# A change to a kernel

A Trainium2 kernel in raw Bass. Each change is traced through the code before it is run; then its result is given, and at the end why.

## The inputs

From the reference program:

~~~python
D_MODEL = 1024
BATCH = 1
SEQ = 512
DEPTH = 1
CTX_LEN = 256
GRID_W = 64
D_MIX = D_MODEL
HEAD_DIM = 64
ATT_HEADS = 8
ATT_KV_HEADS = 2
GQA_GROUP = ATT_HEADS // ATT_KV_HEADS
D_ATT = ATT_HEADS * HEAD_DIM
D_ATT_KV = ATT_KV_HEADS * HEAD_DIM
ATT_SCALE = HEAD_DIM ** -0.5
ROPE_THETA = 10000.0
ROPE_PAIRS = HEAD_DIM // 4
Q_BLOCK = 128
RWKV_HEADS = 8
RWKV_HEAD = 64
D_RWKV = RWKV_HEADS * RWKV_HEAD
D_DECAY_LORA = 64
D_AAA_LORA = 64
D_GATE_LORA = 128
D_RWKV_IN = 3 * D_RWKV + D_DECAY_LORA + D_AAA_LORA + D_GATE_LORA
D_IN = D_ATT + 2 * D_ATT_KV + D_RWKV_IN
ATT_CUTS = (D_ATT, D_ATT + D_ATT_KV, D_ATT + 2 * D_ATT_KV)
RWKV_CUTS = (D_RWKV, 2 * D_RWKV, 3 * D_RWKV, 3 * D_RWKV + D_DECAY_LORA,
             3 * D_RWKV + D_DECAY_LORA + D_AAA_LORA)
N_EXPERTS = 16
CAPACITY_FACTOR = 2
D_EXPERT = D_MODEL
N_MOD = 6
LN_EPS = 1e-5
RMS_EPS = 1e-6
GN_EPS = 64e-5
L2_EPS = 1e-12
ALPHA = (2.0 * DEPTH) ** 0.25
BETA = (8.0 * DEPTH) ** -0.25
DEPTH_2 = 2
N_HEADS_DIL = 6
def setup_inputs(seed=0):
    out = dict(first_inputs(seed))
    for name, value in second_inputs(seed + 1).items():
        if name != "x":
            out[name + "_2"] = value
    return out
def setup_inputs(seed=0):
    import zlib
    import numpy as np
    out = dict(_drawn_inputs(seed))
    spreads = {}
    factors = {'q_gain': 8.0,
     'k_gain': 8.0,
     'decay_up': 8.0,
     'lnx_g': 4.031,
     'lnx_b': 8.0,
     'diff_subln_gain_2': 4.851}
    for name, (base, spread) in spreads.items():
        noise = np.random.default_rng([zlib.crc32(name.encode()), seed]).standard_normal(out[name].shape)
        drawn = base * np.exp(spread * noise) if base else spread * noise
        out[name] = __import__('jax').numpy.asarray(drawn.astype(out[name].dtype))
    for name, factor in factors.items():
        out[name] = (out[name] * factor).astype(out[name].dtype)
    return out
~~~

## The kernel

This version passes the check below. Parts that the changes do not touch are left out, as marked.

~~~python
from contextlib import ExitStack
import math
import numpy as np
import concourse.bass as bass
from concourse import mybir
F32 = mybir.dt.float32
F32R = mybir.dt.float32r
ALU = mybir.AluOpType
ACT = mybir.ActivationFunctionType
AX = mybir.AxisListType
P = 128
D = 1024
KD = D // P
T, TC = 512, 256
NT, NTC = T // P, TC // P
NTA = NT + NTC
NALL = T + TC
HD = 64
NH, NKV = 8, 2
NE, CAP = 16, 64
# ... lines 21 to 29 left out
def constants():
    t = np.arange(P)
    ident = np.eye(P, dtype=np.float32)
# ... lines 33 to 44 left out
    gram = np.concatenate([incl, strict, incl], -1)
# ... lines 46 to 54 left out
    hsel = np.kron(np.eye(2), np.ones((64, 1))).astype(np.float32)
# ... lines 56 to 62 left out
    mult = np.zeros(rel.shape)
# ... lines 64 to 72 left out
    return {"k_ident": ident, "k_cum": cum, "k_gram": gram, "k_lev": lev, "k_ones2": ones2,
            "k_hsel": hsel, "k_rope": rope, "k_slots": slots,
# ... lines 75 to 78 left out
    def past(self, *key):
        lane, n = self.known.get(key, ("pe", 0))
        assert not self.final or key in self.known, key
        return self.sems[lane], n
class Lane:
    def __init__(self, name, engine, sem, marks):
        self.name, self.engine, self.sem, self.marks = name, engine, sem, marks
        self.wait_ge = engine.wait_ge
        self.n = 0
    def did(self, ins, *key):
        self.n += 1
        if key:
            self.marks.now[key] = (self.name, self.n)
# ... lines 92 to 95 left out
def build(nc, a, out, known, final, upto, debug):
    ctx = ExitStack()
    marks = Marks(known, final)
    with ctx:
# ... lines 100 to 115 left out
        banks = ctx.enter_context(nc.psum_tensor("banks", [P, 8, 512], F32))
# ... lines 117 to 151 left out
        past = marks.past
        V, S, TE, G = nc.vector, nc.scalar, nc.tensor, nc.gpsimd
        views = {"final_x": None}
        def program(l_):
# ... lines 156 to 319 left out
            ident = keep.take(P)
# ... lines 321 to 323 left out
            small("const", [(ident, a["k_ident"])])
# ... lines 325 to 397 left out
            def silu_c(l):
                l.did(V.reduce_sum(sel, ident.rearrange("p (a b) -> p b a", b=32), axis=AX.X).then_inc(l.sem, 1))
# ... lines 400 to 412 left out
            products("c_T", [{"have": ("mod", "const"), "by": "act", "read": silu_c_read,
                              "mms": [("t", lambda b: b[:, 0:16], c16[0:16, :], ident[0:16, 0:16])]},
                             {"by": "dve", "read": bcol_read,
                              "mms": [("t", lambda b: b[:, 0:48], rows48[0:48, :], ident[0:48, 0:48])] +
                                     [("t", (lambda b, j=j: b[:, 24 + j:40:2]), rows8[0:8, j::2], ident[0:8, 0:8]) for j in range(2)]}],
                     dve_extra=silu_c, pool_fn=fill_ones)
            class Mods:
# ... lines 420 to 440 left out
                def spread(self, l, i):
# ... lines 442 to 446 left out
                    if n // 2 in (2, 5):
                        for j in range(4):
                            TE.matmul(banks[:, 4 + i % 4, j * P:(j + 1) * P],
                                      ident[0:48, 4 * n + j:4 * n + j + 1].to_broadcast([48, P]), self.brow[0:48, :],
# ... lines 451 to 490 left out
            def transpose_groups(src, dst_of, n_tiles, tile0, nk, col=None, width=P):
                gs = []
                for k in range(nk):
# ... lines 494 to 506 left out
                    gs.append({"by": halves(k), "read": read, "mms": [
                        ("t", (lambda b, i=i: b[:, i * P:(i + 1) * P]), src(tile0 + i)[:, k * P:(k + 1) * P], ident)
# ... lines 509 to 537 left out
            small("qk", [(gain2[:, 0:HD], a["q_gain"].to_broadcast([P, HD])), (gain2[:, HD:2 * HD], a["k_gain"].to_broadcast([P, HD])),
# ... lines 539 to 599 left out
            def h_pe(l):
                l.wait_ge(*smalls["cols"])
                l.wait_ge(*past("end", "norm1", "dve"))
                l.did(TE.transpose(banks[:, 0, 0:34], rows[0:34, :], ident[0:34, 0:34]).then_inc(l.sem, 1), "h", "cols")
                def turn(k):
# ... lines 605 to 609 left out
                    for t in range(NT):
                        ins = TE.transpose(banks[:, 4 + k % 4, t * P:(t + 1) * P], xn[:, t, k * P:(k + 1) * P], ident)
                    l.did(ins.then_inc(l.sem, 1), "h", "turned", k)
                def turn_ctx(c):
                    l.wait_ge(*past("h", "hi", 4 + c))
                    l.wait_ge(*past("h", "full", 4 + c))
                    for j in range(2):
                        for t in range(NTC):
                            ins = TE.transpose(banks[:, 4 + c, (2 * j + t) * P:(2 * j + t + 1) * P],
                                               xn[:, NT + t, (2 * c + j) * P:(2 * c + j + 1) * P], ident)
# ... lines 620 to 632 left out
                for i in range(6):
                    TE.matmul(banks[:, 3, 0:P], ident, ident, start=True, stop=True)
# ... lines 635 to 713 left out
            def attention(name, pairs, width, score, val, dst, scale, bufs, bias=None, lam=None, need=(), mid=None, pool_fn=None,
# ... lines 715 to 764 left out
                            l.did(ins.then_inc(l.sem, 1), name, "S", 2 * k + v)
# ... lines 766 to 771 left out
                def f_pe(l):
                    if not prior:
                        first_scores(l)
                    def unread(k):
                        b, c = tb_of[k, 0]
                        if nset == 1:
                            return
                        if c >= 3:
                            l.wait_ge(*past(name, "T", *by_cnt[c - 3]))
                        elif prior and k == 0:
                            prior["turn"](l)
                        for i in range(3):
                            TE.matmul(banks[:, b, 0:P], ident, ident, start=True, stop=True)
                    def hold(c):
# ... lines 786 to 789 left out
                        TE.matmul(banks[:, 4 + c % 3, :], ident, ident.unsqueeze(1).to_broadcast([P, 4, P]), start=True, stop=True)
                    def turn(k):
                        unread(k)
# ... lines 793 to 796 left out
                        for g in groups(k):
# ... lines 798 to 800 left out
                            for m, (v, j) in enumerate(tiles(k)[4 * g:4 * g + 4]):
                                ins = TE.transpose(banks[:, b, m * P:(m + 1) * P], sb(2 * k + v)[:, j * P:(j + 1) * P], ident)
# ... lines 803 to 818 left out
                    for k in range(N + 2):
# ... lines 820 to 835 left out
                        if 2 <= k <= N:
                            unread(k - 1)
# ... lines 838 to 847 left out
                def f_dve(l):
# ... lines 849 to 865 left out
                                                         op0=ALU.mult, op1=ALU.add).then_inc(l.sem, 1), name, "P", u)
                        else:
                            l.did(V.tensor_scalar(p1, p1, c[:, 4:5], None, ALU.mult).then_inc(l.sem, 1), name, "P", u)
# ... lines 869 to 884 left out
                    for u in range(2 * N + lag):
                        if u < 2 * N:
# ... lines 887 to 896 left out
                            else:
                                v = sb(u).rearrange("p (s n) -> p s n", s=2)[:, :, 0:w]
                                l.did(V.scalar_tensor_tensor(out=v, in0=banks[:, sbank(u, 0):sbank(u, 0) + 2, 0:w], scalar=scale,
                                                             in1=bias(h, t).unsqueeze(1).to_broadcast([P, 2, w]),
# ... lines 901 to 973 left out
            def part_two():
# ... lines 975 to 993 left out
                def qk_dve(l):
# ... lines 995 to 1010 left out
                    for t in range(NT):
                        v = heads10(qkv[:, t, 0:640])
                        l.did(V.tensor_tensor(v, v, rms[:, 0, 10 * t:10 * t + 10].unsqueeze(2).to_broadcast([P, 10, HD]), ALU.mult).then_inc(l.sem, 1))
                    for t in range(NTC):
                        v = heads10(kvc[:, t, 0:128])
                        l.did(V.tensor_tensor(v, v, rms[:, 0, 40 + 2 * t:42 + 2 * t].unsqueeze(2).to_broadcast([P, 2, HD]), ALU.mult).then_inc(l.sem, 1))
                    l.wait_ge(*l.own())
                    l.wait_ge(*smalls["qk"])
                    for t in range(NT):
                        l.did(V.tensor_tensor(heads10(qkv[:, t, 0:512]), heads10(qkv[:, t, 0:512]),
                                              gain2[:, 0:HD].unsqueeze(1).to_broadcast([P, NH, HD]), ALU.mult).then_inc(l.sem, 1))
                        l.did(V.tensor_tensor(heads10(qkv[:, t, 512:640]), heads10(qkv[:, t, 512:640]),
                                              gain2[:, HD:2 * HD].unsqueeze(1).to_broadcast([P, NKV, HD]), ALU.mult).then_inc(l.sem, 1))
                    for t in range(NTC):
                        l.did(V.tensor_tensor(heads10(kvc[:, t, 0:128]), heads10(kvc[:, t, 0:128]),
                                              gain2[:, HD:2 * HD].unsqueeze(1).to_broadcast([P, NKV, HD]), ALU.mult).then_inc(l.sem, 1))
                    l.wait_ge(*l.own())
                    for t in range(NT):
# ... lines 1029 to 1031 left out
                        cs = tab[:, 0].unsqueeze(1).to_broadcast([P, 10, 2, 16])
                        sn = tab[:, 1].unsqueeze(1).to_broadcast([P, 10, 2, 16])
# ... lines 1034 to 1051 left out
                def qk_pool(l):
                    l.did(G.memset(pad2, 0.0).then_inc(l.sem, 1), "pad2_clear")
                    l.did(G.tensor_copy(wide2, sel[:, 0:1].to_broadcast([P, P])).then_inc(l.sem, 1), "wide2")
# ... lines 1055 to 1057 left out
                def turn_qk(first_scores):
                    def f_pe(l):
                        l.wait_ge(*past("roped"))
                        l.wait_ge(*past(md, "part", last - 3))
                        for t in range(NT):
                            ins = TE.transpose(banks[:, 0, t * P:(t + 1) * P], qkv[:, t, 512:640], ident)
                        l.did(ins.then_inc(l.sem, 1), qt, "k_made", 0)
                        l.wait_ge(*past(md, "part", last - 2))
                        for t in range(NTC):
                            ins = TE.transpose(banks[:, 1, t * P:(t + 1) * P], kvc[:, t, 0:P], ident)
                        l.did(ins.then_inc(l.sem, 1), qt, "k_made", 1)
                        for p in range(4):
# ... lines 1070 to 1073 left out
                            for t in range(NT):
                                for e, h in enumerate(PAIRED[p]):
                                    ins = TE.matmul(banks[64 * e:64 * e + 64, q_bank[p], t * P:(t + 1) * P], qkv[:, t, h * HD:(h + 1) * HD], ident,
# ... lines 1077 to 1135 left out
            def part_three():
# ... lines 1137 to 1148 left out
                hsel = low.take(2)
# ... lines 1150 to 1158 left out
                vtm = hole.take(NTA, 4, P)
                home = (0, 2, 3, 1, 4, 5)
                vt = lambda c: vtm[:, home[c]]
# ... lines 1162 to 1164 left out
                bonus = high.take(NT, 8)
# ... lines 1166 to 1194 left out
                sq, rkx = shaped(flat[:, 0:4 * NALL], (4, NALL)), shaped(flat[:, 4 * NALL:4 * NALL + 4 * T], (4, T))
# ... lines 1196 to 1199 left out
                lm = lambda d, i: levm[:, d, i, :].unsqueeze(1).to_broadcast([P, 8, 32])
                one = stats[:, 192:224].unsqueeze(1).to_broadcast([P, 8, 32])
# ... lines 1202 to 1205 left out
                small("rwkv", [(masks, a["k_gram"].rearrange("d p n -> p d n")),
                               (levm, a["k_lev"].rearrange("d p l n -> p d l n")),
                               (cum, a["k_cum"].rearrange("d p n -> p d n")),
                               (ones2, a["k_ones2"]), (hsel, a["k_hsel"]),
                               (w0[:, 0, :], a["decay_w0"][0, 0:1, :].to_broadcast([P, 512])),
                               (w0[:, 1, :], a["decay_w0"][0, 1:2, :].to_broadcast([P, 512])),
# ... lines 1212 to 1216 left out
                def keys_pool(l):
# ... lines 1218 to 1223 left out
                    for j in range(4):
                        l.did(G.tensor_tensor(rkx[:, j, :], sft[:, R + j, 0:T], sft[:, K_ + j, 0:T], ALU.mult).then_inc(l.sem, 1))
                    l.wait_ge(*l.own())
                    for j in range(4):
                        l.did(G.tensor_scalar(rkx[:, j, :], rkx[:, j, :], cols[:, 22 + j:23 + j], None, ALU.mult).then_inc(l.sem, 1), "rkx")
# ... lines 1229 to 1271 left out
                def w_dve(l, n, d):
                    nm, sb_, swb = f"rk{n}", sums_bank(n, d), flat4(sums_mem(n, d))
                    l.wait_ge(*past(nm, "in", d))
                    if n:
                        l.wait_ge(*past(f"rk{n - 1 + d}", "BK1", 1 - d))
                        l.wait_ge(*past(f"rk{n - 1 + d}", "BK0", 1 - d))
# ... lines 1278 to 1282 left out
                def kd_dve(l, n, d):
                    nm = f"rk{n}"
                    l.wait_ge(*past(nm, "th", d))
                    if (n, d) == (1, 1):
                        l.wait_ge(*past("rk0", "BK1", 1))
                    l.did(V.scalar_tensor_tensor(out=BK(n, d, 1), in0=BK(n, d, 0), scalar=-1.0,
                                                 in1=halfk.unsqueeze(2).to_broadcast([P, 4, P]), op0=ALU.add, op1=ALU.mult)
# ... lines 1290 to 1301 left out
                def BK0_dve(l, n, d):
# ... lines 1303 to 1305 left out
                    l.did(V.scalar_tensor_tensor(out=BK(n, d, 0), in0=BK(n, d, 0), scalar=0.5, in1=Em, op0=ALU.mult, op1=ALU.mult)
                          .then_inc(l.sem, 1), nm, "BK0", d)
# ... lines 1308 to 1317 left out
                ro, at, LAST = "rw_open", "attend", 4 * NT - 1
                ctxs = slice(T, NALL)
                x_bank = (4, 5, 6, 7)
# ... lines 1321 to 1327 left out
                def tail_squares(l):
                    l.wait_ge(*past("kk_sq", 3))
                    for c in range(2):
# ... lines 1331 to 1333 left out
                        l.did(ins.then_inc(l.sem, 1), ro, "ctx_squares", c)
                    cum_pe(l, 0, 0)
                def x_squares(l, j):
                    if j < 2:
                        l.wait_ge(*past(ro, "ctx_max", j))
                    elif j == 2:
                        l.wait_ge(*past(at, "T", LAST, 2))
                    else:
                        l.wait_ge(*past(at, "out", 3))
                    ins = TE.matmul(banks[:, x_bank[j], :], ones2, sq[:, j, 0:T], start=True, stop=True)
                    l.did(ins.then_inc(l.sem, 1), ro, "squares", j)
                def x_max(l, j):
                    l.wait_ge(*past(ro, "squares", j))
                    l.did(V.tensor_scalar(sq[:, j, 0:T], banks[:, x_bank[j], :], L2_EPS ** 2, None, ALU.max).then_inc(l.sem, 1), ro, "max", j)
                def over_act(l, ts, ready, name):
                    l.wait_ge(*ready)
                    l.did(S.activation(sq[:, :, ts], sq[:, :, ts], ACT.Ln).then_inc(l.sem, 1))
                    l.wait_ge(*l.own())
                    l.did(S.activation(sq[:, :, ts], sq[:, :, ts], ACT.Exp, scale=-0.5).then_inc(l.sem, 1), ro, name)
                def kkn_scaled(l, ts, ready):
                    l.wait_ge(*ready)
                    l.did(V.tensor_tensor(kkn[:, :, ts], kkn[:, :, ts], sq[:, :, ts], ALU.mult).then_inc(l.sem, 1), "kkn", ts.start)
                def turn_v(l, t):
                    if t >= 2:
                        l.wait_ge(*past(ro, "vtm", t - 2))
                    else:
                        l.wait_ge(*past("core0", "Amf", 1, 1))
                    for j in range(4):
                        ins = TE.transpose(banks[:, t % 2, j * P:(j + 1) * P], sft[:, V_ + j, t * P:(t + 1) * P], ident)
                    l.did(ins.then_inc(l.sem, 1), ro, "turned", t)
# ... lines 1364 to 1377 stand in the diff
                def open_pe(l):
                    x_squares(l, 0)
                    cum_pe(l, 0, 1)
                    x_squares(l, 1)
                    x_squares(l, 2)
                def tail_act(l):
                    l.wait_ge(*past("half"))
                    th_act(l, 0, 0)
                def open_act(l):
                    sw_act(l, 0, 0)
                    th_act(l, 0, 1)
                    sw_act(l, 0, 1)
                    over_act(l, ctxs, past(ro, "ctx_max", 1), "ctx_over")
                    l.wait_ge(*past(at, "pv", LAST))
                    exps_act(l, 0, 0)
                    exps_act(l, 0, 1)
                    attend_out(l)
                def open_dve(l):
                    w_dve(l, 0, 0)
                    w_dve(l, 0, 1)
                    plus_dve(l, 0, 0)
                    for c in range(2):
                        l.wait_ge(*past(ro, "ctx_squares", c))
                        l.did(V.tensor_scalar(sq[:, 2 * c:2 * c + 2, ctxs], banks[:, 4 + c, :].rearrange("p (j n) -> p j n", j=2),
                                              L2_EPS ** 2, None, ALU.max).then_inc(l.sem, 1), ro, "ctx_max", c)
                    plus_dve(l, 0, 1)
                    l.wait_ge(*past(at, "turned", LAST, 2))
                    kd_dve(l, 0, 0)
                    kd_dve(l, 0, 1)
                    x_max(l, 0)
                    x_max(l, 1)
                    kkn_scaled(l, ctxs, past(ro, "ctx_over"))
                    l.wait_ge(*l.own())
                    for d in range(2):
                        bb_dve(l, 0, d)
                        RA0_dve(l, 0, d)
                        BK0_dve(l, 0, d)
                def open_pool(l):
                    l.wait_ge(*past(at, "turned", LAST, 2))
# ... lines 1417 to 1422 stand in the diff
                first_scores_, attend_out = next(attend)
                views["turn_qk"](first_scores_)
                next(attend, None)
                stage("rw_open", fence=False, pe=open_pe, act=open_act, dve=open_dve, pool=open_pool)
                wo = a["w_out"][0].rearrange("(k p) n -> p k n", p=P)
                last_keys = [(f"rk{NTA - 1}", "BK0", 1), (f"rk{NTA - 1}", "cum", 1)]
                small("gate", [(gup, a["gate_up"][0]), (lg, a["lnx_g"].to_broadcast([P, 512])),
                               (lb, a["lnx_b"].to_broadcast([P, 512]))], when=last_keys)
                small("w_out_att", [(wo_att, wo[:, 0:4, :])])
                D_ = lambda n: base.at + n * D
                x1, g1, b1 = region(D_(0), NT, D), region(D_(8), D), region(D_(7), D)
                xrow = lambda t: a["x"][0][t * P:(t + 1) * P, :]
                small("ln1_first", [(g1, a["ln1_g"].to_broadcast([P, D])), (b1, a["ln1_b"].to_broadcast([P, D])),
                                    (x1[:, 2, :], xrow(2))], when=[(f"rk{NTA - 1}", "RA1", 0), (f"rk{NTA - 1}", "RA1", 1)])
                small("w_out_rw", [(wo_rw, wo[:, 4:KD, :])], when=[(f"seq{NTA - 2}", "Y_made", 1)])
                small("ln1_tile1", [(x1[:, 1, :], xrow(1))], when=[("fixed", 1), ("fixed", 2)])
                wt, last = "w_out", {}
                def attended(l, t, hf):
                    for k in range(4):
                        ins = TE.matmul(banks[:, 2 * t + hf, :], mixT[:, k, t * P:(t + 1) * P],
                                        wo_att[:, k, hf * 512:(hf + 1) * 512], start=(k == 0), stop=False)
                    l.did(ins.then_inc(l.sem, 1), wt, "attended", t, hf)
                heads8 = lambda ap: ap.rearrange("p (h n) -> p h n", n=HD)
                over8 = lambda ap: ap.unsqueeze(2).to_broadcast([P, 8, HD])
                gn = "group_norm"
# ... lines 1448 to 1457 left out
                def fixed_pool(l, t):
                    l.did(G.tensor_tensor(heads8(fixed[:, t, :]), vt(t).rearrange("p q (x c) -> p (q x) c", x=2), over8(bonus[:, t, :]),
# ... lines 1460 to 1507 left out
                def step(n):
                    nm, nx, co, m, co_m, sq_m = f"rk{n}", f"rk{n + 1}", f"core{n}", n - 1, f"core{n - 1}", f"seq{n - 1}"
                    more = n < NTA - 1
                    has_y = lambda k, d: order[d][k] < NT
                    own_bank = lambda d, h: (2, 6 if n else 0)[d] + h
                    def step_pe(l):
                        def own_products(d):
                            l.wait_ge(*past(nm, "RA0", d))
                            l.wait_ge(*past(nm, "BK0", d))
                            if n and d == 0:
                                l.wait_ge(*past(nm, "Em", 1))
                            elif n:
                                for dd in range(2):
                                    l.wait_ge(*past(co_m, "XTf", dd))
                            for j in range(4):
                                for h, hs in enumerate(halves64):
                                    ins = TE.matmul(banks[:, own_bank(d, h), j * P:(j + 1) * P], RA(n, d)[hs, j, 0:P], BK(n, d, 0)[hs, j, :],
                                                    start=True, stop=True)
                            l.did(ins.then_inc(l.sem, 1), co, "Am_made", d)
                        def gram(q):
                            d, j = q // 4, q % 4
                            l.wait_ge(*past(nm, "RA1", d))
                            l.wait_ge(*past(nm, "BK1", d))
                            if q:
                                l.wait_ge(*past(co, "Gm", q - 1, 1))
                            elif n:
# ... lines 1534 to 1540 stand in the diff
                                                    RA(n, d)[hs, j, 128 - 128 * e:256], start=True, stop=True)
                            l.did(ins.then_inc(l.sem, 1), co, "gram", q)
                        def level_p(i, d):
                            l.wait_ge(*past(co, "Al", i, d))
                            l.wait_ge(*past(co, "XT", i - 1, d))
                            if i == 1 and n:
                                l.wait_ge(*past(co_m, "BKt", 1))
                            elif i == 1:
                                l.wait_ge(*past(ro, "max", d))
                            for g in range(8 * d, 8 * d + 8):
                                for b in range(4):
                                    ins = TE.matmul(cols_of(lower(d), g)[quad(b)], Al[quad(b), (i - 1) % 2, g, :], XTp[quad(b), g, :],
                                                    start=True, stop=True, tile_position=(32 * b, 32 * b))
                            l.did(ins.then_inc(l.sem, 1), co, "P1_made", i, d)
                        def level_x(i, d):
                            l.wait_ge(*past(co, "P1", i, d))
                            if i == 1:
                                l.wait_ge(*past(co, "Amf", 1, 1))
                                if n == 0:
                                    l.wait_ge(*past(ro, "max", 2 + d))
                            for g in range(8 * d, 8 * d + 8):
                                for b in range(4):
                                    ins = TE.matmul(cols_of(upper(d), g)[quad(b)], packed(P1s, d)[quad(b), g % 8, :], Xp[quad(b), g, :],
                                                    start=True, stop=True, tile_position=(32 * b, 32 * b))
                            l.did(ins.then_inc(l.sem, 1), co, "X_made", i, d)
                        def pair_p(d):
# ... lines 1567 to 1607 left out
                        def turn(d):
                            if d:
                                l.wait_ge(*past(co, "BKt", 0))
                            for c in range(2):
                                for q2 in range(2):
                                    for e in range(2):
                                        ins = TE.transpose(banks[:, 4 + c, (2 * q2 + e) * P:(2 * q2 + e + 1) * P],
                                                           BK(n, d, e)[:, 2 * c + q2, :], ident)
# ... lines 1616 to 1633 left out
                            l.wait_ge(*past(f"core{k}", "XTf", d))
                            l.wait_ge(*past(f"core{k}", "XT_first", d))
                            l.wait_ge(*past(f"seq{k}", "W", d))
                            for q in range(4 * d, 4 * d + 4):
                                for h, hs in enumerate(halves64):
                                    ins = TE.matmul(banks[:, d, js(q)][:, hs], XTf[:, 8 * d + 4 * h + q % 4, :], W_[:, d, q % 4, hs],
                                                    start=True, stop=True)
                            l.did(ins.then_inc(l.sem, 1), f"seq{k}", "U_made", d)
                        def for_y(k, d):
                            if k < 0 or not has_y(k, d):
                                return
                            c = order[d][k]
                            l.wait_ge(*past(f"seq{k}", "U", d))
                            for q in range(4 * d, 4 * d + 4):
                                TE.matmul(banks[:, d, js(q)], RA(k, d)[:, q % 4, P:256], state[:, d, q % 4, :], start=True, stop=False)
                                for h, hs in enumerate(halves64):
                                    o = banks[:, d, js(q)][:, hs]
                                    TE.matmul(o, Gm[:, q, h, 0:P], U_[:, d, q % 4, hs], start=False, stop=False)
                                    ins = TE.matmul(o, Gm[:, q, h, 256:384], vt(c)[:, q % 4, hs], start=False, stop=(h == 1))
                            l.did(ins.then_inc(l.sem, 1), f"seq{k}", "Y_made", d)
                        def for_state(k, d):
                            if k < 0:
                                return
                            l.wait_ge(*past(f"seq{k}", "y" if has_y(k, d) else "U", d))
                            l.wait_ge(*past(f"core{k}", "BKt", 1))
                            for q in range(4 * d, 4 * d + 4):
# ... lines 1660 to 1675 stand in the diff
                        if more:
                            in_pe(l, n + 1, 0)
                        else:
                            gate_pe(l, 1)
                            gate_pe(l, 0)
                        if n == 0:
                            turn_v(l, 0)
                            turn_v(l, 1)
                        level_p(2, 0)
                        level_p(2, 1)
                        for_y(m, 0)
                        level_x(2, 0)
                        for_y(m, 1)
                        level_x(2, 1)
                        if n == 0:
                            turn_v(l, 2)
                            turn_v(l, 3)
                        if more:
                            cum_pe(l, n + 1, 0)
                        else:
                            gate_pe(l, 2)
                        level_p(3, 0)
                        if n == 0:
                            turn_v(l, 4)
                            turn_v(l, 5)
                        for_state(m, 0)
# ... lines 1702 to 1709 stand in the diff
                        else:
                            gate_pe(l, 3)
                        level_x(3, 1)
                        gram(0)
                        level_p(4, 0)
                        if not more:
                            l.wait_ge(*smalls["w_out_att"])
                            l.wait_ge(*past("gtm", 2))
# ... lines 1718 to 1725 stand in the diff
                        else:
                            l.wait_ge(*past("gtm", 3))
# ... lines 1728 to 1736 stand in the diff
                        gram(6)
                        whole_x()
                        if more:
                            turn(0)
                            gram(7)
                            turn(1)
                        else:
                            gram(7)
                            last.update(w=for_w, u=for_u, y=for_y)
                    def step_act(l):
                        def pack(d):
                            l.wait_ge(*past(co, "Am_made", d))
                            for b in (0, 1):
                                o = own_bank(d, 0)
                                l.did(S.activation(packed(Am32, d)[quad(b)].rearrange("p (h j) n -> p h j n", h=2),
                                                   banks[quad(b), o:o + 2, :].rearrange("p h (j n) -> p h j n", j=4)[:, :, :, quad(b)],
                                                   ACT.Copy).then_inc(l.sem, 1), co, "Am32", d)
                        def whole(d):
                            l.wait_ge(*past(co, "Am32_high", d))
                            for h in range(2):
                                l.did(S.activation(Amf[:, d, 4 * h:4 * h + 4, :], four(banks[:, own_bank(d, h), :])[:, :, 32 * d:32 * d + 96],
                                                   ACT.Copy).then_inc(l.sem, 1), co, "Amf", d, h)
                        def p1(i, d):
                            l.wait_ge(*past(co, "P1_made", i, d))
                            l.did(S.activation(packed(P1s, d), of32(lower(d)), ACT.Copy).then_inc(l.sem, 1), co, "P1", i, d)
# ... lines 1762 to 1813 left out
                        if more:
# ... lines 1815 to 1817 left out
                            else:
                                over_act(l, slice(0, T), past(ro, "max", 3), "over")
# ... lines 1820 to 1854 left out
                    def step_dve(l):
# ... lines 1856 to 1862 left out
                        def gm(q):
                            l.wait_ge(*past(co, "gram", q))
# ... lines 1865 to 1903 left out
                        def sum_out(k, d):
# ... lines 1905 to 1909 left out
                            whole_s = (four(banks[:, d, :]), ones2.unsqueeze(1).to_broadcast([P, 4, P]))
                            l.did(V.tensor_tensor(sum_ if k else state[:, d], *whole_s, ALU.mult).then_inc(l.sem, 1), f"seq{k}", "sum", d)
                        def state_out(k, d):
# ... lines 1913 to 1920 left out
                            l.did(V.tensor_tensor(state[:, d], state[:, d], hop[:, d, :].unsqueeze(2).to_broadcast([P, 4, P]),
# ... lines 1922 to 1943 left out
                        y_out(m, 0)
                        add(2, 0)
                        if more:
                            plus_dve(l, n + 1, 0)
                        y_out(m, 1)
                        add(2, 1)
                        if not more:
                            for d in range(2):
                                l.wait_ge(*past(nm, "RA1", d))
                            mean_dve(l, 1)
                        if more:
                            kd_dve(l, n + 1, 0)
                            bb_dve(l, n + 1, 0)
                        if n == 0:
                            vtm_copy(l, 2)
                            vtm_copy(l, 3)
                            kkn_scaled(l, slice(0, T), past(ro, "over"))
                        sum_out(m, 0)
                        state_out(m, 0)
                        sum_out(m, 1)
                        add(3, 0)
                        state_out(m, 1)
                        if n == 0:
                            vtm_copy(l, 4)
                            vtm_copy(l, 5)
# ... lines 1969 to 1976 stand in the diff
                            RA0_dve(l, n + 1, 0)
                        else:
                            mean_dve(l, 2)
                        gm(1)
                        add(4, 0)
                        if more:
                            plus_dve(l, n + 1, 1)
                        else:
                            var_dve(l, 1)
                        gm(2)
                        add(4, 1)
                        if more:
                            kd_dve(l, n + 1, 1)
                        else:
                            var_dve(l, 2)
                        gm(3)
                        if more:
                            bb_dve(l, n + 1, 1)
# ... lines 1995 to 2000 stand in the diff
                        gm(6)
                        if more:
                            BK0_dve(l, n + 1, 1)
                        wholes(0)
                        wholes(1)
                        gm(7)
                        if not more:
                            scaled_dve(l, 1)
                            scaled_dve(l, 2)
                            last.update(y_out=y_out)
                    def step_pool(l):
                        def masked(i, d):
                            if i > 2:
                                l.wait_ge(*past(co, "P1_made", i - 2, d))
                            l.wait_ge(*past(co, "Am32", d))
                            l.wait_ge(*past(co, "Am32_high", d))
                            l.did(G.tensor_tensor(Al[:, (i - 1) % 2, 8 * d:8 * d + 8, :], packed(Am32, d), lm(d, i), ALU.mult)
                                  .then_inc(l.sem, 1), co, "Al", i, d)
                        for i in LEVELS:
                            for d in range(2):
                                masked(i, d)
                        if more:
                            BK1_pool(l, n + 1, 0)
                            RA1_pool(l, n + 1, 0)
                        else:
# ... lines 2026 to 2048 left out
                views.update(ytm=ytm, vtm=vtm, bonus=bonus)
# ... lines 2050 to 2053 left out
            def part_four():
# ... lines 2055 to 2090 left out
                def out_pe(l):
# ... lines 2092 to 2098 left out
                    def turn_y(t, bank):
# ... lines 2100 to 2102 left out
                        for j in range(4):
                            ins = TE.transpose(banks[:, bank, j * P:(j + 1) * P], ytm[:, t, j * P:(j + 1) * P], ident)
                        l.did(ins.then_inc(l.sem, 1), wt, "y_turned", t)
                    def turn(t):
                        l.wait_ge(*past(wt, "xh", t))
                        for hf in range(2):
                            for i in range(4):
                                k = 4 * hf + i
                                ins = TE.transpose(banks[:, 2 * t + hf, i * P:(i + 1) * P], pairs_of(xh[:, at_xh[t], :], k), ident)
# ... lines 2112 to 2153 left out
                    def unread(count):
                        for i in range(count):
                            TE.matmul(banks[:, 3, :], ident, ident.unsqueeze(1).to_broadcast([P, 4, P]), start=True, stop=True)
# ... lines 2157 to 2160 left out
                    unread(1)
                    turn(0)
                    logits(2)
                    unread(1)
                    logits(0)
                    turn(3)
                    unread(1)
                    logits(3)
                    unread(2)
                    l.wait_ge(*past(wt, "aff"))
                    for t in range(NT):
                        ins = TE.transpose(banks[0:NE, 1, t * P:(t + 1) * P], aff[:, t, :], ident)
                    l.did(ins.then_inc(l.sem, 1), wt, "affT")
                    for r in range(CAP // 8):
                        l.wait_ge(*past(wt, "round", r))
                        unread(2)
                    l.wait_ge(*past(wt, "rank_rows"))
                    for t in range(NT):
                        ins = TE.transpose(banks[:, 2, t * NE:(t + 1) * NE], work[0:NE, 0, t * P:(t + 1) * P], ident[0:NE, 0:NE])
                    l.did(ins.then_inc(l.sem, 1), wt, "rank_cols")
                    unread(3)
# ... lines 2182 to 2232 left out
                def out_dve(l):
# ... lines 2234 to 2286 left out
                    l.did(V.tensor_tensor(aff, lg, mx4.unsqueeze(2).to_broadcast([P, NT, NE]), ALU.subtract).then_inc(l.sem, 1), wt, "shifted")
# ... lines 2288 to 2292 left out
                    l.did(V.tensor_tensor(aff, aff, sm4.unsqueeze(2).to_broadcast([P, NT, NE]), ALU.mult).then_inc(l.sem, 1), wt, "aff")
# ... lines 2294 to 2303 left out
                    taken, count = work[0:NE, 0, :], work[0:NE, 1, :]
                    l.did(V.tensor_scalar(taken, cur, 0.0, None, ALU.is_lt).then_inc(l.sem, 1))
                    l.wait_ge(*l.own())
                    l.did(V.tensor_tensor_scan(out=count, data0=taken, data1=taken, initial=0.0, op0=ALU.add, op1=ALU.max).then_inc(l.sem, 1))
                    l.wait_ge(*l.own())
                    l.did(V.tensor_tensor(taken, taken, count, ALU.mult).then_inc(l.sem, 1), wt, "rank_rows")
# ... lines 2310 to 2313 left out
                    for h, (e0, n) in enumerate(((0, 4), (4, 4), (8, 8))):
                        eh = slice(e0, e0 + n)
                        for t in range(NT):
                            l.did(V.tensor_tensor(es(G1[:, t, :])[:, eh, :], slots.unsqueeze(1).to_broadcast([P, n, CAP]),
                                                  rank[:, t, eh].unsqueeze(2).to_broadcast([P, n, CAP]), ALU.is_equal).then_inc(l.sem, 1),
# ... lines 2319 to 2348 left out
                for q in range(PAIRS + 1):
# ... lines 2350 to 2354 left out
                    if q == 4:
                        small("ln2", [(g2, a["ln2_g"].to_broadcast([P, D])), (b2, a["ln2_b"].to_broadcast([P, D]))])
# ... lines 2357 to 2360 left out
                def ex_pe(l):
# ... lines 2362 to 2377 left out
                    def turn_slots(q):
                        l.wait_ge(*past(ex, "xin", 12 + q if q < 4 else (18, 19, 22, 23)[q - 4]))
                        for t in range(NT):
                            ins = TE.transpose(banks[:, slots_home[q], t * P:(t + 1) * P], G1_f[:, t, q * P:(q + 1) * P], ident)
# ... lines 2382 to 2420 left out
                    def turn_hid(q):
# ... lines 2422 to 2430 left out
                        for hf in range(2):
                            for i in range(4):
                                k = 4 * hf + i
                                ins = TE.transpose(banks[:, 4 + hf, i * P:(i + 1) * P], pairs_of(hid[:, q % 2, :], k), ident)
# ... lines 2435 to 2619 left out
            def part_five():
# ... lines 2621 to 2636 left out
                small("open", [(first_gain, gains[0, 0, :].unsqueeze(0).to_broadcast([P, D])),
# ... lines 2638 to 2640 left out
                small("second", [(ones2, a["k_ones2"]), (sbk, a["k_sb"]),
                                 (lamp, a["diff_lambda_2"].rearrange("l a n -> (l a n)").unsqueeze(0).to_broadcast([P, 256]))],
# ... lines 2643 to 2672 left out
                def gain_rows(key, mine, following, after):
                    row_of = lambda at_: gains[at_[0], at_[1], :].unsqueeze(0).to_broadcast([P, D])
                    small(key, [(dst, row_of(at_)) for dst, at_ in ((grow, mine), (gnext, following)) if at_], after=after)
                def turn_x(l, name, t):
                    l.wait_ge(*past(name, "xs", t))
                    for hf in range(2):
                        for i in range(4):
                            k = 4 * hf + i
                            ins = TE.transpose(banks[:, 2 * t + hf, i * P:(i + 1) * P], xs[:, t, k * P:(k + 1) * P], ident)
# ... lines 2682 to 2783 left out
                def opening(ahead):
# ... lines 2785 to 2790 left out
                    def f_pe(l):
                        l.wait_ge(*smalls["open"])
                        l.wait_ge(*past(ex, "read_up", q))
                        l.did(TE.transpose(banks[:, 3, 0:98], grows[0:98, :], ident[0:98, 0:98]).then_inc(l.sem, 1), name, "gains")
                        def unread(t, count):
                            for i in range(count):
                                TE.matmul(banks[:, 2 * t, :], ident, ident.unsqueeze(1).to_broadcast([P, 4, P]), start=True, stop=True)
                        for t in range(NT):
# ... lines 2799 to 2802 left out
                            unread(t, 6 if t == 0 else 4)
# ... lines 2804 to 2908 left out
                def ffn(l_, f_, early, behind, hooks=None):
# ... lines 2910 to 3161 left out
                                l.did(ins.then_inc(l.sem, 1), sx, "P", p, v)
# ... lines 3163 to 3199 left out
                    def s_dve(l):
# ... lines 3201 to 3203 left out
                        def outer(v):
                            c12_21 = sums_of(v)[1]
                            l.wait_ge(*past(sx, "P", 4, v))
                            l.did(V.tensor_tensor(c12_21, in_place(v, 1, 2), c51[:, v % 2, 1:2, :].to_broadcast([P, 2, T // 2]), ALU.add)
# ... lines 3208 to 3298 left out
                def mixer(l_, early, behind):
# ... lines 3300 to 3539 left out
                    def st_dve(l):
                        def mask(buf):
                            for v in (buf[:, 0:1024].rearrange("p (a n) -> p a n", a=2)[:, :, 0:P],
                                      buf[:, 896:1152].rearrange("p (a n) -> p a n", a=2)):
                                l.did(V.tensor_tensor(v, v, sbk[:, 2, :].unsqueeze(1).to_broadcast([P, 2, P]), ALU.mult).then_inc(l.sem, 1))
# ... lines 3545 to 3707 left out
~~~

## The check

Each version is built for the chip and then run in the instruction-level simulator with its race detector on. The run must end, and the outputs must be finite and agree with the reference within bounds. A version can fail by a data race, a semaphore race, a deadlock, NaN or inf, wrong values, a read of memory that it has not written, or a refusal by the build. The simulator fills memory that was never written with NaN and refuses most reads of bytes that still belong to an earlier tile.

## Change 1, to the kernel above

~~~diff
--- before.py
+++ after.py
@@ -1364,14 +1364,17 @@
                 def vtm_copy(l, t):
                     l.wait_ge(*past(ro, "turned", t))
                     l.did(V.tensor_copy(vt(t).rearrange("p q c -> p (q c)"), banks[:, t % 2, :]).then_inc(l.sem, 1), ro, "vtm", t)
-                def bonus_pe(l):
-                    l.wait_ge(*past("rkx"))
-                    l.wait_ge(*past(ro, "vtm", 4))
-                    for t in range(NT):
-                        for j in range(4):
-                            ins = TE.matmul(banks[:, 0, 8 * t + 2 * j:8 * t + 2 * j + 2], rkx[:, j, t * P:(t + 1) * P], hsel,
-                                            start=True, stop=True)
-                    l.did(ins.then_inc(l.sem, 1), ro, "bonus_made")
+                def bonus_pe(l, t):
+                    if t == 0:
+                        l.wait_ge(*past("rkx"))
+                    for j in range(4):
+                        ins = TE.matmul(banks[:, 0, 8 * t + 2 * j:8 * t + 2 * j + 2], rkx[:, j, t * P:(t + 1) * P], hsel,
+                                        start=True, stop=True)
+                    if t == NT - 1:
+                        l.did(ins.then_inc(l.sem, 1), ro, "bonus_made")
+                def unread(bank, count):
+                    for i in range(count):
+                        TE.matmul(banks[:, bank, :], ident, ident.unsqueeze(1).to_broadcast([P, 4, P]), start=True, stop=True)
                 def bonus_dve(l):
                     l.wait_ge(*past(ro, "bonus_made"))
                     l.did(V.tensor_copy(bonus.rearrange("p t c -> p (t c)"), banks[:, 0, 0:32]).then_inc(l.sem, 1), ro, "bonus")
@@ -1417,6 +1420,8 @@
                     l.did(G.memset(XTf, 0.0).then_inc(l.sem, 1))
                     l.did(G.memset(X64a, 0.0).then_inc(l.sem, 1), "rw_open", "zeros")
                     for d in range(2):
+                        if d:
+                            l.wait_ge(*past("rk0", "BK0", 0))
                         RA1_pool(l, 0, d)
                         BK1_pool(l, 0, d)
                 attend = views["attend"](lora_act, keys_pool, {"in": tail_in, "squares": tail_squares, "act": tail_act})
@@ -1534,7 +1539,8 @@
                                 for dd in range(2):
                                     l.wait_ge(*past(sq_m, "sum", dd))
                             else:
-                                l.wait_ge(*past(ro, "bonus"))
+                                l.wait_ge(*past(ro, "vtm", 4))
+                                l.wait_ge(*past(ro, "vtm", 5))
                             for e in range(2):
                                 for h, hs in enumerate(halves64):
                                     ins = TE.matmul(banks[:, h, 128 + 128 * e:256 + 256 * e], BK(n, d, e)[hs, j, :],
@@ -1660,16 +1666,20 @@
                                 TE.matmul(banks[:, d, js(q)], BKt[:, q, 0, :], U_[:, d, q % 4, :], start=True, stop=False)
                                 ins = TE.matmul(banks[:, d, js(q)], BKt[:, q, 1, :], vt(order[d][k])[:, q % 4, :], start=False, stop=True)
                             l.did(ins.then_inc(l.sem, 1), f"seq{k}", "S_made", d)
+                        if n == 0:
+                            l.wait_ge(*past(at, "out", 3))
+                            unread(x_bank[3], 3)
+                            x_squares(l, 3)
                         own_products(0)
                         own_products(1)
-                        if n == 0:
-                            x_squares(l, 3)
                         for_w(m, 0)
                         level_p(1, 0)
                         for_w(m, 1)
                         level_p(1, 1)
                         level_x(1, 0)
                         for_u(m, 0)
+                        if n == 0:
+                            unread(0, 1)
                         level_x(1, 1)
                         for_u(m, 1)
                         l.wait_ge(*past(co, "Amf", 0, 1))
@@ -1702,8 +1712,6 @@
                         level_p(3, 1)
                         for_state(m, 1)
                         level_x(3, 0)
-                        if n == 0:
-                            bonus_pe(l)
                         if more:
                             l.wait_ge(*past(nx, "Em", 0))
                             in_pe(l, n + 1, 1)
@@ -1718,8 +1726,12 @@
                             attended(l, 1, 0)
                         level_p(4, 1)
                         gram(1)
+                        if n == 0:
+                            bonus_pe(l, 0)
                         level_x(4, 0)
                         gram(2)
+                        if n == 0:
+                            bonus_pe(l, 1)
                         level_x(4, 1)
                         if more:
                             cum_pe(l, n + 1, 1)
@@ -1728,9 +1740,13 @@
                             attended(l, 1, 1)
                         pair_p(0)
                         gram(3)
+                        if n == 0:
+                            bonus_pe(l, 2)
                         pair_p(1)
                         pair_x(0)
                         gram(4)
+                        if n == 0:
+                            bonus_pe(l, 3)
                         pair_x(1)
                         gram(5)
                         whole_p()
@@ -1969,8 +1985,6 @@
                         add(3, 1)
                         if more:
                             BK0_dve(l, n + 1, 0)
-                        if n == 0:
-                            bonus_dve(l)
                         gm(0)
                         if more:
                             w_dve(l, n + 1, 1)
@@ -1995,6 +2009,8 @@
                         gm(4)
                         pairs(0)
                         pairs(1)
+                        if n == 0:
+                            bonus_dve(l)
                         gm(5)
                         if more:
                             RA0_dve(l, n + 1, 1)
~~~

### Trace

1. The diff in order.
 - `bonus_pe` becomes `bonus_pe(l, t)`. One call writes bank 0 columns 8t to 8t+7; the `rkx` wait stays for t=0, the wait `past(ro, "vtm", 4)` goes, and `bonus_made` is marked at t=3.
 - New `unread(bank, count)`: identity matmuls over all 512 columns of a bank.
 - `open_pool`: for d=1 a wait on `("rk0", "BK0", 0)`.
 - `gram(0)` at n=0: `past(ro, "bonus")` is replaced by `vtm` 4 and 5.
 - `step_pe`, n=0: `at out 3`, three dummies in bank 7 and `x_squares(l, 3)` move ahead of `own_products`; one dummy in bank 0 goes before `level_x(1, 1)`.
 - `bonus_pe` leaves its place after `level_x(3, 0)`; its quarters follow gram 1, 2, 3 and 4.
 - `bonus_dve` moves from before `gm(0)` to between `pairs(1)` and `gm(5)`.

2. Are the dummies legal? `ident` is [128,128], moving operand [128,4,128], output 512 fp32 columns, exactly one 2 KiB bank. The same operand form stands in `attention` and `out_pe`. `x_bank[3]` is 7. Legal.

3. Bank 7: could the dummies destroy something unread? The new wait `l.wait_ge(*past(at, "out", 3))` stands before them, and it is the very wait that `x_squares` has for j=3. The later `x_squares` overwrites the dummies from the same engine, and matmuls complete in program order. `x_max` for j=3 waits on `squares 3`, which comes after. This closes.

4. Does moving `x_squares(l, 3)` ahead make a cycle? It waits on ACT's `attend_out`, the last entry of `open_act`, which precedes the ACT step stage. Before it come the exps, which depend on `cum` products that PE issues in its tail and `open_pe`, all earlier on PE. The former order had PE waiting for the same mark after `own_products`. Could `attend_out` need `own_products`? It is attention's output, whose matmuls end before `open_pe`; its body is left out, but nothing printed ties it to `core0`. No cycle shown.

5. Bank 0 dummy before `level_x(1, 1)`: at n=0, `own_bank(1, h)` is 0+h, so `own_products(1)` fills banks 0 and 1, read by `pack(1)`, the high half of Am32, and `whole(1)`. The preceding `level_x(1, 0)` executes `l.wait_ge(*past(co, "Amf", 1, 1))`. `whole(1)` waits on `Am32_high` 1 and reads h=0 before h=1 on strict-FIFO ACT. Thus those readers are finished. `for_u(-1, 0)` returns nothing at m=-1. The next user is `turn_v(l, 0)` on PE. Closed for the printed readers.

6. Pool wait: who makes `("rk0","BK0",0)`? `BK0_dve` has `.then_inc(l.sem, 1), nm, "BK0", d`, called for d=0 in `open_dve` before any d=1 work of that loop. Pool has already issued RA1 and BK1 for d=0. Could DVE's d=0 chain wait for Pool's d=1 work? The head of `BK0_dve` (1303 to 1305) is left out; a dependence on d=1 would be odd, and `kd_dve` waits on `BK1` 1 only for (1,1), much later. No cycle shown.

7. `gram(0)` at n=0 writes banks 0 and 1, columns 128 to 255 for e=0 and 256 to 511 for e=1. Previous users of whole banks 0 and 1 are `turn_v` 4 and 5, read by `vtm_copy` 4 and 5. The new waits name both. DVE issues them before `gm(0)`, so no cycle. Closed.

8. Removed wait `vtm 4` in the bonus: bonus 0 now follows gram 0, which waited on it. Overwriting the turned v tile is therefore safe. The columns 0 to 31 are not written by any gram (they start at 128). `start=True` clears bits only, and no open accumulation lives in bank 0 at that moment, since `for_y` and `for_state` return for m=-1. Values are kept.

9. Is bank 0 free of other engines when the bonus quarters write it? PE, n=0: `gram(1)`, increment `gram 1`, `bonus_pe(l, 0)`, `level_x(4, 0)`, `gram(2)`. DVE: `gm(1)` does `l.wait_ge(*past(co, "gram", q))` and then evacuates the gram out of banks 0 and 1 (its body is left out, but `gram(q)` for q>0 waits on `past(co, "Gm", q - 1, 1)` for exactly this reason). Between gram 1 and bonus 0 the only wait is `rkx`, long satisfied by Pool. So the completion that releases `gm(1)` to read bank 0 also lets PE go straight on into four matmuls in bank 0, columns 0 to 7, all 128 partitions. Nothing orders the two.

10. Do disjoint columns rescue this? The Trainium skill's PSUM page says no: two engines on one bank and 32-partition quadrant at once collide, even on disjoint columns, and PSUM is to be guarded by bank and quadrant, not by address. The bonus outputs span all four quadrants. The former code agrees: `gram(0)` waited on `past(ro, "bonus")`, although bonus used 0 to 31 and gram 128 to 511.

11. The remaining quarters. Bonus 1 follows gram 2 with `gm(2)` unwaited; bonus 2 follows gram 3, beside `gm(3)`; bonus 3 follows gram 4, beside `gm(4)`. Each is the same pair. `level_x(4, 0)` between them waits on P1, not on Gm, and stands after bonus 0 anyway.

12. `bonus_dve` waits on `bonus_made`, issued by PE after gram 4, before `pair_x(1)`; DVE's `pairs` come from `pair_p`/`pair_x` products. `pair_x(0)` precedes gram 4 and `pair_x(1)` follows bonus 3, neither waiting on `bonus`, so no deadlock is seen. But the only mark of DVE that `gram(5)` waits on is `Gm 4`, which is recorded before `bonus_dve`. PE may thus write bank 0 from 128 on while DVE reads 0 to 31: a second unordered pair, depending on the left-out waits of `pair_x`.

13. `rkx` is now read later, at bonus 3. Whether another buffer takes over that part of `flat` meanwhile lies in left-out lines. The reader of `bonus`, `fixed_pool`, has its waits left out too; they cannot be judged.

14. Weighing: the dummies, the Pool wait and the gram waits hold. The first fault met is bonus 0 in bank 0 against `gm(1)`'s read of bank 0, present on every schedule because both are released by gram 1. It would be reported as a PSUM conflict before any value is compared. The doubt left is whether the detector goes by bank or by bytes; by bytes the version would likely pass. The forecast is a data race.

Verdict before the run: it fails with a data race (chance of passing: 23 in 100).

### Result

The version failed with a data race.

~~~text
PsumBankConflict: PSUM bank conflict (core 0): DVE READ(banks) and the earlier PE WRITE(banks) both use PSUM bank 0, partitions 0-31, and nothing orders them: the earlier instruction is PE instruction #2245 and engine DVE is only synchronized with PE instructions through #2241.
Prior Instruction I-3553 :  PE Matmult out=[dt.float32@banks_set+6:[[4096, 128], [1, 2]]] in=[dt.float32@ring_set+8896:[[16384, 128], [1, 2]], dt.float32@ring_set+4608:[[16384, 128], [1, 128]]] start_tensor_calc=True stop_tensor_calc=True tile_size=(128, 128) tile_position=(0, 0) 
Current Instruction I-28601 : DVE TensorTensor wait:S[pe_results]>=220 out=[dt.float32@ring_set+768:[[16384, 128], [1, 384]]] in=[dt.float32@banks_set+128:[[4096, 128], [1, 384]], dt.float32@ring_set+7680:[[16384, 128], [1, 384]]] op=AluOpType.mult  update:S[dve_results]++1
~~~

## Trying a fix

Step 9 holds: #2245 is quarter 0's last matmul (j=3, columns 6 and 7), against `gm(1)`'s read of bank 0 from 128. Each quarter must follow `Gm` q-1 and precede `gram` q's increment, which the body of `gram` gives; step 12's `gram(5)` needs `bonus`.

~~~diff
--- before.py
+++ after.py
@@ -1542,4 +1542,8 @@
                                 l.wait_ge(*past(ro, "vtm", 4))
                                 l.wait_ge(*past(ro, "vtm", 5))
+                            if n == 0 and 0 < q < 5:
+                                bonus_pe(l, q - 1)
+                            if n == 0 and q == 5:
+                                l.wait_ge(*past(ro, "bonus"))
                             for e in range(2):
                                 for h, hs in enumerate(halves64):
@@ -1727,10 +1731,6 @@
                         level_p(4, 1)
                         gram(1)
-                        if n == 0:
-                            bonus_pe(l, 0)
                         level_x(4, 0)
                         gram(2)
-                        if n == 0:
-                            bonus_pe(l, 1)
                         level_x(4, 1)
                         if more:
@@ -1741,11 +1741,7 @@
                         pair_p(0)
                         gram(3)
-                        if n == 0:
-                            bonus_pe(l, 2)
                         pair_p(1)
                         pair_x(0)
                         gram(4)
-                        if n == 0:
-                            bonus_pe(l, 3)
                         pair_x(1)
                         gram(5)
~~~

Every quarter now sits between `Gm` q-1 and the increment that releases `gm(q)`. This also protects `rkx`: the message's offsets put it at ring 3072 to 5119, while `gm(4)` writes from 3072, now after quarter 3. `gram(5)` waits for `bonus_dve`, which follows `pairs(1)`. A deadlock would need those pairs to depend on `gram(5)` or later, which is unlikely. Left-out users of bank 0 or of `bonus` remain a small risk. Chance of passing: 86 in 100.

The patched version passed the check.

The run confirms that the patched version passes; it was not run on a chip. The patch cures the fault and gives up the quarters' overlap with `gm`. The wait on `bonus` in `gram(5)` was not tested alone. The cause's "must" is too strong: quarter 0 could also stand directly after a wait on `Gm` 1. The `rkx` overlap and the order of `pairs(1)` rest on left-out lines.

## Why change 1 failed

The deciding rule comes from the Trainium skill's PSUM page, and the message applies it: accesses by two engines are ordered per bank and quadrant, not per address. Before the change, `bonus_pe` and `bonus_dve` both came ahead of `gram(0)`, which waited on `past(ro, "bonus")`, so no gram or evacuation could meet them in bank 0. The page measures PE writes against VectorE reads at disjoint columns as raising `PSUM_COLLISION` and returning wrong data, so a chip would be harmed when the two overlap; not run here.

The trace in hindsight. The forecast was right. Step 9 decided it and step 10 gave the rule. The result settles step 14's doubt: the checker goes by bank, not by bytes. Step 12's second pair, `bonus_dve` against `gram(5)`, is not named by the message and is likely real unless left-out waits of `pair_x` order it; the patched version orders it with the wait on `bonus`. The later quarters of step 11 are also not named; the patched version orders them too. Steps 4, 6, 12 and 13 rested partly on left-out lines; the patched version keeps the Pool wait and the early `x_squares(l, 3)`, so neither deadlocks there. Step 13's doubt about `rkx` likely hid a further race: by the message's offsets, `gm(4)` writes over the start of `rkx`, and in the failing version quarter 3 still read it after `gram(4)` had released `gm(4)`. If so, step 14 was too hopeful in saying that by bytes the version would likely pass: that race is over the same SBUF bytes.

To carry over. When matmuls are moved in between a marked PSUM write and its evacuation, check whether the mark that releases the reader covers them and whether they share its bank and quadrant, even at disjoint columns.
